# A change to a kernel

A Trainium2 kernel in raw Bass. Each change is traced through the code before it is run; then its result is given, and at the end why.

## The inputs

From the reference program:

~~~python
D_MODEL = 1024
BATCH = 1
SEQ = 512
DEPTH = 2
GRID_W = 64
CTX_LEN = 256
HEAD_DIM = 64
N_Q_HEADS = 8
N_KV_HEADS = 2
GQA_GROUP = N_Q_HEADS // N_KV_HEADS
ROPE_THETA = 10000.0
Q_BLOCK = 128
DN_HEADS = 4
DN_HEAD_DIM = 64
CONV_K = 5
HG_HEADS = 4
HG_HEAD_DIM = 64
CHUNK = 64
N_EXPERTS = 16
D_EXPERT = 1408
CAPACITY_FACTOR = 2
MOD_INIT = 0.5
ATTN_Q_W = N_Q_HEADS * HEAD_DIM
ATTN_KV_W = N_KV_HEADS * HEAD_DIM
DN_W = DN_HEADS * DN_HEAD_DIM
HG_W = HG_HEADS * HG_HEAD_DIM
IN_COLS = ATTN_Q_W + 2 * ATTN_KV_W + 4 * DN_W + 4 * DN_HEADS + 5 * HG_W
kernel_name = 'hybrid_prefix_dit_trunk'
_drawn_inputs = setup_inputs
def setup_inputs(seed: int = 0) -> dict:
    key = jax.random.key(seed)
    ks = jax.random.split(key, 20)
    f32 = jnp.float32
    def nrm(k, shape, scale):
        return jax.random.normal(k, shape, f32) * scale
    dt = jnp.exp(jax.random.uniform(ks[12], (DEPTH, 2, DN_HEADS), f32, math.log(1e-3), math.log(1e-1)))
    return {
        'x': nrm(ks[0], (BATCH, SEQ, D_MODEL), 1.0),
        'c': nrm(ks[1], (BATCH, D_MODEL), 1.0),
        'ctx': nrm(ks[2], (BATCH, CTX_LEN, D_MODEL), 1.0),
        'c_ctx': nrm(ks[3], (D_MODEL,), 1.0),
        'w_mod': nrm(ks[4], (DEPTH, D_MODEL, 6 * D_MODEL), MOD_INIT * D_MODEL ** -0.5),
        'b_mod': nrm(ks[5], (DEPTH, 6 * D_MODEL), 0.01),
        'w_in': nrm(ks[6], (DEPTH, D_MODEL, IN_COLS), D_MODEL ** -0.5),
        'w_out': nrm(ks[7], (DEPTH, D_MODEL, D_MODEL), D_MODEL ** -0.5),
        'attn_q_norm': 1.0 + nrm(ks[8], (DEPTH, HEAD_DIM), 0.1),
        'attn_k_norm': 1.0 + nrm(ks[9], (DEPTH, HEAD_DIM), 0.1),
        'dn_conv': nrm(ks[10], (DEPTH, CONV_K, 3 * DN_W), CONV_K ** -0.5),
        'dn_a_log': jnp.log(jax.random.uniform(ks[11], (DEPTH, 2, DN_HEADS), f32, 1.0, 16.0)),
        'dn_dt_bias': dt + jnp.log(-jnp.expm1(-dt)),
        'dn_norm': 1.0 + nrm(ks[13], (DEPTH, DN_HEAD_DIM), 0.1),
        'hg_lower_bounds': nrm(ks[14], (DEPTH, 2, HG_W), 0.1),
        'hg_norm': 1.0 + nrm(ks[15], (DEPTH, HG_HEAD_DIM), 0.1),
        'moe_router': nrm(ks[16], (DEPTH, D_MODEL, N_EXPERTS), D_MODEL ** -0.5),
        'moe_w_gate': nrm(ks[17], (DEPTH, N_EXPERTS, D_MODEL, D_EXPERT), D_MODEL ** -0.5),
        'moe_w_up': nrm(ks[18], (DEPTH, N_EXPERTS, D_MODEL, D_EXPERT), D_MODEL ** -0.5),
        'moe_w_down': nrm(ks[19], (DEPTH, N_EXPERTS, D_EXPERT, D_MODEL), D_EXPERT ** -0.5),
    }
def setup_inputs(seed=0):
    import zlib
    import numpy as np
    out = dict(_drawn_inputs(seed))
    spreads = {}
    factors = {'ctx': 2.798,
     'b_mod': 4.637,
     'attn_q_norm': 8.0,
     'attn_k_norm': 8.0,
     'dn_norm': 3.743,
     'hg_lower_bounds': 8.0,
     'hg_norm': 3.715}
    for name, (base, spread) in spreads.items():
        noise = np.random.default_rng([zlib.crc32(name.encode()), seed]).standard_normal(out[name].shape)
        drawn = base * np.exp(spread * noise) if base else spread * noise
        out[name] = jnp.asarray(drawn.astype(out[name].dtype))
    for name, factor in factors.items():
        out[name] = (out[name] * factor).astype(out[name].dtype)
    return out
~~~

## The kernel

This version passes the check below. Parts that the changes do not touch are left out, as marked.

~~~python
from contextlib import ExitStack
import concourse.bass as bass
from concourse import mybir
import numpy as np
F32 = mybir.dt.float32
F32R = mybir.dt.float32r
I32 = mybir.dt.int32
U32 = mybir.dt.uint32
ACT = mybir.ActivationFunctionType
ALU = mybir.AluOpType
AX = mybir.AxisListType.X
P = 128
DEPTH, D = 2, 1024
CTX, LAT = 256, 512
TOK = CTX + LAT
NT, NT_CTX, NT_LAT = TOK // P, CTX // P, LAT // P
KT = D // P
# ... lines 18 to 20 left out
CHUNK = 64
# ... lines 22 to 26 left out
NE, FF = 16, 1408
FT = FF // P
CAP_L, CAP_C = 2 * LAT // NE, 2 * CTX // NE
CAP = CAP_L + CAP_C
EPS = 1e-6
GRID_W = 64
# ... lines 33 to 36 left out
N_IN = 7 + 7 * DEPTH
N_FIRST = 5
LOADS = N_MOD + len(GROUPS) + 2
WRING = 2
X_AT = 43616
# ... lines 42 to 47 stand in the diff
CONST = {}
def _layout():
    at = 0
    for name, n in (("ident", 128), ("lvl0", 7 * 64), ("lvl1", 7 * 64), ("strict0", 128), ("strict1", 128),
                    ("incl0", 128), ("incl1", 128), ("chunkind", 256), ("causal0", 64), ("causal1", 64),
# ... lines 53 to 57 left out
def constants():
# ... lines 59 to 64 left out
    def put(name, a):
        at, n = CONST[name]
# ... lines 67 to 94 left out
    row, col = (t // GRID_W).astype(np.float32), (t % GRID_W).astype(np.float32)
# ... lines 96 to 103 left out
        self.sem, self.per_layer = sem, per_layer
    def n(self, layer, count):
        return layer * self.per_layer + count
def trunk_program(nc, t):
    ctx = ExitStack()
    with ctx:
        def sb(name, shape, dt=F32):
            return ctx.enter_context(nc.sbuf_tensor(name, shape, dt))
        def sem(name, per_layer=0):
            return Signal(ctx.enter_context(nc.semaphore(name)), per_layer)
# ... lines 114 to 136 left out
        eb = sb("eb", [P, NT, DNH])
        ec = sb("ec", [P, 2, NCH])
        rw = sb("rw", [P, DEPTH, KT, NE])
        affc = sb("affc", [P, NT_LAT, 48])
        row_of = sb("row_of", [CAP, NE], I32)
        w_of = sb("w_of", [CAP, NE])
        lmax = sb("lmax", [P, NT])
        selM = sb("selM", [2, CAP])
        arena_at = -(-nc.sbuf_base // 64) * 64
        arena = nc.alloc_sbuf_tensor_at("arena", [P, ARENA], F32, offset=arena_at)
        def share(name, at, *dims, dt=F32R):
            n = int(np.prod(dims))
            assert at + n <= ARENA
            v = nc.alloc_sbuf_tensor_at(name, [P, n], dt, offset=arena_at + 4 * at)[:, :]
            if len(dims) == 1:
                return v
            names = "abcde"[:len(dims)]
            return v.rearrange(f"p ({' '.join(names)}) -> p {' '.join(names)}", **dict(zip(names, dims)))
        ps = ctx.enter_context(nc.psum_tensor("ps", [P, 8, 512], F32))
# ... lines 156 to 163 left out
        def cst(name):
            at, n = CONST[name]
            return const[:, at:at + n]
        rows = view(42000, P)[0:84, :]
        ident = cst("ident")
# ... lines 169 to 194 left out
        S = view(9216, NCH, 2, HD)
# ... lines 196 to 223 left out
        gu = [share(f"gu{i}", 2 * FF * i, 2 * FF, dt=F32) for i in range(4)]
        gu_lo = [share(f"gu_lo{i}", 2 * FF * i, 2 * FF) for i in range(4)]
        down = share("down", 11264, FT, D, dt=F32)
        down_lo = share("down_lo", 11264, FT, D)
        hi = [share(f"hi{i}", at, 2 * FF) for i, at in enumerate((31616, 34432, X_AT, X_AT + 2 * FF))]
# ... lines 229 to 233 left out
        chosen = view(40512, CAP)
        weight = view(40608, CAP)
        affT = view(41824, TOK)
        xtok = view(22528, D)
        sg = view(24576, FF)
# ... lines 239 to 248 stand in the diff
        y_low = view(25984, D)
        s_gate = view(27392, FT, CAP_L)
        h2 = view(40384, FT, CAP_L)
        xn_rows = nc.dram_tensor("xn_rows", (TOK, D), F32, kind="Internal").ap()
        x_rows = nc.dram_tensor("x_rows", (TOK, D), F32, kind="Internal").ap()
# ... lines 254 to 361 left out
        x_out = sem("x_out", 16)
# ... lines 363 to 367 left out
        xtm = sem("xtm", 2 * NE)
        xe_w = sem("xe_w", 2 * NE)
        xe_a = sem("xe_a", NE)
        xe_p = sem("xe_p", NE)
        guld = [sem(f"guld{i}", 64 * NE) for i in range(4)]
        dld = [sem(f"dld{i}", 16 * NE) for i in range(3)]
        hi_a = sem("hi_a", USES * NE)
        lo_v = sem("lo_v", USES * NE)
        used = sem("used", USES * NE)
        gate_cp = sem("gate_cp")
        fold_g = sem("fold_g")
        sil_a = sem("sil_a")
        up_a = sem("up_a")
        up_v = sem("up_v")
        fold_u = sem("fold_u")
        y_sum = sem("y_sum")
        h2_v = sem("h2_v")
        hs_a = sem("hs_a")
# ... lines 386 to 391 stand in the diff
        hta = sem("hta")
        ye_v = sem("ye_v", 2 * NE + 1)
        act_step = sem("act_step")
        dve_step = sem("dve_step")
# ... lines 396 to 425 left out
        def sync_program(sp):
            for layer in range(DEPTH):
                for g, (src, n) in enumerate(loads(layer)):
                    k = layer * LOADS + g
                    if k >= WRING:
                        sp.wait_ge(wfree.sem, k - WRING + 1)
                    if g == N_MOD + len(GROUPS):
                        sp.wait_ge(houtv.sem, houtv.n(layer, 2 * len(out_tiles(layer))))
                    if layer and g == 0:
                        sp.wait_ge(used.sem, used.n(layer - 1, USES * NE))
                    if g == 2:
                        for r in range(2):
                            sp.dma_start(modrow[r:r + 1, :], t["b_mod"][layer:layer + 1, :]).then_inc(bmod.sem, 16)
# ... lines 439 to 441 left out
            sp.wait_ge(x_out.sem, x_out.n(DEPTH - 1, 16))
            sp.wait_ge(scat.sem, scat.n(DEPTH - 1, 16 * NE))
        def scalar_program(act):
# ... lines 445 to 463 left out
            nc.scalar.activation(rowsT[:, :], ps[:, 7, 0:84], ACT.Copy).then_inc(s_cond.sem, 1)
            nc.scalar.activation(condT[:, :], ps[:, 7, 68:84], ACT.Silu).then_inc(s_cond.sem, 1)
# ... lines 466 to 476 left out
        def act_norm(act, layer, which):
            act.wait_ge(s_in.sem, 16 * (N_IN - N_FIRST))
            if which == 0 and layer:
                act.wait_ge(scat.sem, scat.n(layer - 1, 16 * NE))
                act.wait_ge(used.sem, used.n(layer - 1, USES * NE))
# ... lines 482 to 489 left out
            if which == 1:
                rows_at, keep = (x_rows, NT) if layer < DEPTH - 1 else (t["out"][0], NT_LAT)
                act.dma_start(rows_at.rearrange("(i p) d -> p i d", p=P), x[:, NT - keep:NT, :]).then_inc(x_out.sem, 16)
# ... lines 493 to 536 left out
        def tensor_program(pe):
            pe.wait_ge(s_first.sem, 16 * N_FIRST)
            nc.tensor.transpose(ps[:, 7, 0:84], rows[:, :], ident[0:84, 0:84]).then_inc(s_rowsT.sem, 1)
# ... lines 540 to 550 left out
        def pe_mod(pe, layer):
            cT = condT[:, :].rearrange("p (v f) -> p f v", v=2)
            for g in range(N_MOD):
# ... lines 554 to 561 left out
                pe.sem_inc(wfree.sem, 1)
            pe.wait_ge(modadd.sem, modadd.n(layer, N_MOD))
            for m, part in enumerate((0, 1, 3, 4)):
                for f in range(KT):
                    c0 = part * D + f * P
                    at = 2 * (m * KT + f)
                    ins = nc.tensor.transpose(ps[:, 6, at:at + 2], modrow[0:2, c0:c0 + P], ident[0:2, 0:2])
            ins.then_inc(modT.sem, 1)
        def pe_norm(pe, layer, which):
            for f in range(KT):
# ... lines 572 to 577 left out
                for i in range(NT):
                    bank, c0 = (b, i * P) if i < NT_CTX else (b + 1, (i - NT_CTX) * P)
# ... lines 580 to 582 left out
        def pe_proj(pe, layer):
# ... lines 584 to 587 left out
            for u, (g, kind, a, seg, n) in enumerate(units):
# ... lines 589 to 592 left out
                for f in range(KT):
                    out = ps[:, u % 6, 0:n]
                    if kind == "T":
                        lhs, rhs = hT[:, f, a * P:(a + 1) * P], w[:, f, 0:n]
                    else:
                        c0 = (0, CTX)[seg]
                        lhs, rhs = w[:, f, a * P:(a + 1) * P], hT[:, f, c0:c0 + n]
                    ins = nc.tensor.matmul(out, lhsT=lhs, rhs=rhs, start=(f == 0), stop=(f == KT - 1))
                ins.then_inc(proj.sem, 1)
                if u + 1 == len(units) or units[u + 1][0] != g:
                    pe.wait_ge(proj.sem, proj.n(layer, u + 1))
                    pe.sem_inc(wfree.sem, 1)
        def vector_program(dve):
# ... lines 606 to 614 left out
            nc.vector.tensor_tensor(lbw[:, 2, :], b1, lbw[:, 0, :], ALU.subtract).then_inc(s_setup.sem, 1)
# ... lines 616 to 633 left out
        def dve_mod(dve, layer):
            dve.wait_ge(bmod.sem, bmod.n(layer, 32))
            for g in range(N_MOD):
                dve.wait_ge(modmm.sem, modmm.n(layer, g + 1))
                row = modrow[0:2, g * 512:(g + 1) * 512]
# ... lines 639 to 643 left out
                nc.vector.tensor_tensor(dst, ps[0:2, g % 2, :], row, ALU.add).then_inc(modadd.sem, 1)
# ... lines 645 to 757 left out
        def act_attention(act, layer):
            for p in range(5):
# ... lines 760 to 762 left out
                nc.scalar.activation(qkT[:, p, 512:768], ps[:, b + 1, 0:256], ACT.Copy).then_inc(qktev.sem, 1)
# ... lines 764 to 773 left out
            for u in range(attn_units(layer)):
# ... lines 775 to 781 left out
                nc.scalar.activation(probT[u % 2][:, 0:na * P], ps[:, 4, 0:na * P], ACT.Copy).then_inc(pt_a.sem, 1)
# ... lines 783 to 967 left out
                def outputs(i):
                    dve.wait_ge(avm.sem, avm.n(layer, base_o + outs.index(i) + 1))
                    yd = ycat[:, i, 512:768]
                    ot = otmp[:, i].rearrange("p h t -> p (h t)")
                    src = ps[:, 4 + i % 2, 0:256]
                    if d == 0:
                        nc.vector.tensor_tensor(yd, ot, src, ALU.add).then_inc(outv.sem, 1)
                    else:
                        link(nc.vector.tensor_tensor(ot, ot, src, ALU.add))
                        nc.vector.tensor_tensor(yd, yd, ot, ALU.add).then_inc(outv.sem, 1)
# ... lines 978 to 1004 left out
        def act_deltanet(act, layer):
# ... lines 1006 to 1030 left out
            for d in range(2):
# ... lines 1032 to 1041 left out
                for level in range(1, LEVELS):
                    for i in range(NT):
# ... lines 1044 to 1048 left out
                        nc.scalar.activation(Um[:, i], ps[:, 6 + i % 2, 0:256].rearrange("p (h t) -> p h t", h=4),
                                             ACT.Copy).then_inc(uev.sem, 1)
# ... lines 1051 to 1054 left out
                for i in range(NT):
                    act.wait_ge(gmm.sem, gmm.n(layer, base + i + 1))
                    act.wait_ge(gev_v.sem, gev_v.n(layer, base + i + 1))
                    for par in range(2):
                        bank = 2 * (i % 2) + par
# ... lines 1060 to 1207 left out
        def dve_hgrn(dve, layer):
            V = hgt[:, :, 0:256]
            for d in range(2):
# ... lines 1211 to 1225 left out
                for j in range(2):
                    xs = Cc[:, j, :, off:off + CHUNK]
# ... lines 1228 to 1234 left out
                def distance(n):
# ... lines 1236 to 1240 left out
                    xs = Cc[:, j, :, off:off + CHUNK].rearrange("p c (b f h) -> p c b f h", f=2, h=h)
# ... lines 1242 to 1312 left out
        def act_hgrn(act, layer):
            for d in range(2):
# ... lines 1315 to 1337 left out
                for i in range(NT):
                    act.wait_ge(kett.sem, kett.n(layer, 6 * d + i + 1))
                    nc.scalar.activation(ket[:, i, :], ps[:, 6 + i % 2, 0:256], ACT.Copy).then_inc(ketev.sem, 1)
# ... lines 1341 to 1348 left out
        def pe_hgrn(pe, layer):
            pe.wait_ge(outv.sem, outv.n(layer, 2 * len(out_tiles(layer))))
            for d in range(2):
# ... lines 1352 to 1377 left out
                for i in range(NT):
# ... lines 1379 to 1381 left out
                    for par in range(2):
                        for h in range(DNH):
                            hb, pair = h % 2, h // 2
# ... lines 1385 to 1390 left out
                for n, i in enumerate(outs):
                    if n >= 2:
                        pe.wait_ge(houtv.sem, houtv.n(layer, len(outs) * d + n - 1))
                    for par in range(2):
                        c = 2 * i + par
                        for h in range(DNH):
                            hb, pair = h % 2, h // 2
# ... lines 1398 to 1405 left out
        def pe_out(pe, layer):
# ... lines 1407 to 1424 left out
            for g in range(2):
# ... lines 1426 to 1435 left out
                pe.sem_inc(wfree.sem, 1)
        def act_out(act, layer):
            for f in range(6):
# ... lines 1439 to 1442 left out
                nc.scalar.activation(yT[:, f, 512:768], ps[:, b + 1, 0:256], ACT.Copy).then_inc(yt_a.sem, 1)
# ... lines 1444 to 1448 left out
        def dve_out(dve, layer):
# ... lines 1450 to 1457 left out
            for u in range(2 * len(outs)):
# ... lines 1459 to 1462 left out
                    dve.wait_ge(wov.sem, wov.n(layer, u - 1))
                link(nc.vector.tensor_tensor(otmp2[u % 2], ps[:, u % 6, :], gbc[:, v, g * 512:g * 512 + 512], ALU.mult))
                xs = x[:, i, g * 512:g * 512 + 512]
                nc.vector.tensor_tensor(xs, xs, otmp2[u % 2], ALU.add).then_inc(wov.sem, 1)
# ... lines 1467 to 1474 stand in the diff
                    sp.dma_start(gu[k % 4][:, part * FF:(part + 1) * FF], src).then_inc(guld[k % 4].sem, 16)
            def downs(e, n):
# ... lines 1477 to 1483 stand in the diff
            for k in range(4):
                gate_up(0, k)
# ... lines 1486 to 1519 stand in the diff
            pe.wait_ge(hT_v.sem, hT_v.n(layer, 8))
            for bank, c0, n in ((6, CTX, LAT), (7, 0, CTX))[:2 if tiles[0] == 0 else 1]:
                for f in range(KT):
                    ins = nc.tensor.matmul(ps[0:NE, bank, 0:n], lhsT=rw[:, layer, f, :], rhs=hT2[:, f, c0:c0 + n],
                                           start=(f == 0), stop=(f == KT - 1))
# ... lines 1525 to 1544 left out
            def turn_x(e):
                pe.wait_ge(gath.sem, e * 16 + gath.n(layer, 16))
                pe.sem_inc(landed.sem, 1)
                for f in range(KT):
                    bank, c0 = (7, f * rows_e) if folded(layer) else (6 + f // 4, (f % 4) * P)
                    ins = nc.tensor.transpose(ps[:, bank, c0:c0 + rows_e], xtok[0:rows_e, f * P:(f + 1) * P],
# ... lines 1551 to 1579 stand in the diff
                                                       rhs=w[:, c0 + 512 * b:c0 + 512 * b + n],
# ... lines 1581 to 1593 stand in the diff
                                pe.wait_ge(hs_v.sem, e * 2 + hs_v.n(layer, ft // 8 + 1))
                            lhss = [hsplit[:, ft, :, :].rearrange("p a s -> p (a s)")]
                        elif stage == 0:
                            if ft % 4 == 0:
                                pe.wait_ge(hta.sem, e * 3 + hta.n(layer, ft // 4 + 1))
                                pe.wait_ge(hTl.sem, e * 3 + hTl.n(layer, ft // 4 + 1))
                            lhss = [hTm[:, ft, :], hTm_lo[:, ft, :]]
                        else:
                            lhss = [hTm[:, ft, :]]
# ... lines 1603 to 1627 stand in the diff
                        if ft == 4:
# ... lines 1629 to 1664 stand in the diff
                        for v, (n, c0) in enumerate(seqs):
                            bank, at = (7, f * rows_e) if folded(layer) else (6 + half, (f % 4) * P + c0)
                            ins = nc.scalar.activation(xe[:, f, c0:c0 + n], ps[:, bank, at:at + n],
                                                       ACT.Identity, scale=modC[:, 3, f, v:v + 1],
# ... lines 1669 to 1743 stand in the diff
            wide = 48 if both else NE
            nc.vector.memset(affc[:, :, :], -1.0)
            dve.sem_inc(ye_v.sem, 1)
            dve.wait_ge(logitT.sem, logitT.n(layer, 1))
# ... lines 1748 to 1752 left out
            nc.vector.tensor_copy(gateM[0:CAP, 512:1024], ps[0:CAP, 1, :]).then_inc(gm_v.sem, 1)
            t0, nt = tiles[0], len(tiles)
# ... lines 1755 to 1772 left out
            for r in range(CAP_L // 8):
                now, then = affA[r % 2][0:wide, :], affA[(r + 1) % 2][0:wide, :]
                top, at = best[0:wide, 8 * r:8 * r + 8], found[0:wide, 8 * r:8 * r + 8]
# ... lines 1776 to 1785 left out
            nc.vector.tensor_copy(weight[0:NE, 0:CAP_L], best[0:NE, :]).then_inc(picked.sem, 1)
            dve.wait_ge(turned.sem, turned.n(layer, 1))
            nc.vector.tensor_copy(w_of[0:rows_e, :], ps[0:rows_e, 4, NE:2 * NE])
            nc.vector.tensor_copy(row_of[0:rows_e, :], ps[0:rows_e, 4, 0:NE]).then_inc(routed.sem, 1)
# ... lines 1790 to 1800 stand in the diff
                if folded(layer):
                    for half in range(2):
                        cols = slice(512 * half, 512 * half + 512)
                        dve.wait_ge(ylow_a.sem, e * 2 + ylow_a.n(layer, half + 1))
                        link_e(nc.vector.tensor_tensor(y_low[0:rows_e, cols], y_low[0:rows_e, cols],
                                                       ps[0:rows_e, 3 + half, :], ALU.add), e, half)
# ... lines 1807 to 1864 stand in the diff
        def pool_program(pool):
            for layer in range(DEPTH):
                rows_e = expert_shape(layer)[2]
                xsplit = xsplit2 if folded(layer) else xsplit3
                table = x_rows if layer < DEPTH - 1 else t["out"][0]
                def gather(e):
                    nc.gpsimd.indirect_dma_start(
                        out=xtok[0:rows_e, :], out_offset=None, in_=xn_rows[:, :],
                        in_offset=bass.IndirectOffsetOnAxis(ap=row_of[0:rows_e, e:e + 1].bitcast(U32), axis=0)) \
# ... lines 1874 to 1880 stand in the diff
                pool.wait_ge(xn_out.sem, xn_out.n(layer, 16))
                gather(0)
                split_x(0)
                pool.wait_ge(xtm.sem, xtm.n(layer, 2))
                gather(1)
                pool.wait_ge(x_out.sem, x_out.n(layer, 16))
# ... lines 1887 to 1899 stand in the diff
        block.sync(sync_program)
        block.scalar(scalar_program)
        block.tensor(tensor_program)
        block.vector(vector_program)
# ... lines 1904 to 1920 left out
~~~

## The check

Each version is built for the chip and then run in the instruction-level simulator with its race detector on. The run must end, and the outputs must be finite and agree with the reference within bounds. A version can fail by a data race, a semaphore race, a deadlock, NaN or inf, wrong values, a read of memory that it has not written, or a refusal by the build. The simulator fills memory that was never written with NaN and refuses most reads of bytes that still belong to an earlier tile.

## Change 1, to the kernel above

~~~diff
--- before.py
+++ after.py
@@ -42,6 +42,7 @@
 ARENA = X_AT + NT * D
 USES = 16
 PAIRS = 8
+LEAD = 2
 DOWN_GROUPS = [(0, 2), (2, 4), (4, 6), (6, 7), (7, 8), (8, 9), (9, 10), (10, 11)]
 def out_tiles(layer):
     return range(NT_CTX if layer == DEPTH - 1 else 0, NT)
@@ -239,10 +240,10 @@
         xe = view(30208, KT, CAP)
         ye = view(39360, D)
         gateM = view(42592, D)
-        xsplit3 = share("xsplit3", 28672, KT, 2, CAP)
+        xsplit3 = [share(f"xsplit3_{i}", at, KT, 2, CAP) for i, at in enumerate((28672, 25984))]
         hTm = share("hTm", 37248, FT, CAP)
         hTm_lo = share("hTm_lo", 38304, FT, CAP)
-        xsplit2 = share("xsplit2", 28672, KT, 2, CAP_L)
+        xsplit2 = [share(f"xsplit2_{i}", at, KT, 2, CAP_L) for i, at in enumerate((28672, 23552))]
         hsplit = share("hsplit", 37248, FT, 2, CAP_L)
         up_c = sg
         gate_c = view(25984, FF)
@@ -386,6 +387,9 @@
         hs_v = sem("hs_v")
         ylow_a = sem("ylow_a")
         hTl = sem("hTl")
+        silu_table = sb("silu_table", [P, 1])
+        gu_free = sem("gu_free")
+        down_free = sem("down_free")
         h_a = sem("h_a")
         h_v = sem("h_v")
         htm = sem("htm")
@@ -1467,8 +1471,11 @@
         def sp_experts(sp, layer):
             wg, wu, wd = t["moe_w_gate"], t["moe_w_up"], t["moe_w_down"]
             def gate_up(e, k):
-                if k >= 4 or not isinstance(e, int) or e > 0:
-                    sp.wait_ge(used.sem, e * USES + used.n(layer, k - 3 if k >= 4 else k - 11))
+                if not isinstance(e, int) or e > 0:
+                    sp.wait_ge(used.sem, e * USES + used.n(layer, k - 3 if k >= 6 else k - 11))
+                    sp.sem_inc(gu_free.sem, 1)
+                elif k >= 4:
+                    sp.wait_ge(used.sem, used.n(layer, k - 3))
                 for part in range(2):
                     m, row = divmod(2 * k + part, KT)
                     src = (wg, wu)[m][layer, bass.ds(e, 1), row * P:(row + 1) * P, :].rearrange("e p n -> p (e n)")
@@ -1477,7 +1484,8 @@
                 r0, r1 = 4 * n, min(4 * n + 4, FT)
                 if not isinstance(e, int) or e > 0:
                     last = max(d for d, (a, _) in enumerate(DOWN_GROUPS) if a < r1)
-                    sp.wait_ge(used.sem, e * USES + used.n(layer, PAIRS + last + 1 - USES))
+                    sp.wait_ge(used.sem, e * USES + used.n(layer, LEAD + PAIRS + last + 1 - USES))
+                    sp.sem_inc(down_free.sem, 1)
                 src = wd[layer, bass.ds(e, 1), r0 * P:r1 * P, :].rearrange("e (r p) n -> p (e r) n", p=P)
                 sp.dma_start(down[:, r0:r1, :], src).then_inc(dld[n].sem, 16)
             sp.wait_ge(wov.sem, wov.n(layer, 2 * len(out_tiles(layer))))
@@ -1486,34 +1494,46 @@
             sp.wait_ge(logit.sem, logit.n(layer, 1))
             for n in range(3):
                 downs(0, n)
-            for k in range(4, 8):
+            for k in range(4, PAIRS):
                 gate_up(0, k)
-            with sp.Fori(1, NE) as e:
-                for k in range(4):
+            gate_up(1, 0)
+            gate_up(1, 1)
+            with sp.Fori(1, NE - 1) as e:
+                for k in range(2, PAIRS):
                     gate_up(e, k)
+                gate_up(e + 1, 0)
+                gate_up(e + 1, 1)
                 for n in range(3):
                     downs(e, n)
-                for k in range(4, 8):
-                    gate_up(e, k)
+            for k in range(2, PAIRS):
+                gate_up(NE - 1, k)
+            for n in range(3):
+                downs(NE - 1, n)
         def expert_shape(layer):
             tiles = list(out_tiles(layer))
             seqs = [(CAP_L, 0), (CAP_C, CAP_L)][:1 if layer == DEPTH - 1 else 2]
             return tiles, seqs, sum(cap for cap, _ in seqs)
         def folded(layer):
             return layer == DEPTH - 1
-        def hi_part(u):
-            n = 2 * FF if u < PAIRS else (DOWN_GROUPS[u - PAIRS][1] - DOWN_GROUPS[u - PAIRS][0]) * D
-            return hi[u % 4][:, 0:n]
-        def whole(u):
-            if u < PAIRS:
-                return gu[u % 4]
-            r0, r1 = DOWN_GROUPS[u - PAIRS]
+        def use(p, is_last=False):
+            return p + LEAD - (2 if is_last and p >= PAIRS else 0)
+        def pair(p):
+            return (p + 2) % PAIRS
+        def hi_part(p, is_last):
+            n = 2 * FF if p < PAIRS else (DOWN_GROUPS[p - PAIRS][1] - DOWN_GROUPS[p - PAIRS][0]) * D
+            return hi[use(p, is_last) % 4][:, 0:n]
+        def whole(p):
+            if p < PAIRS:
+                return gu[pair(p) % 4]
+            r0, r1 = DOWN_GROUPS[p - PAIRS]
             return down[:, r0:r1, :].rearrange("p r d -> p (r d)")
-        def lo_part(u):
-            if u < PAIRS:
-                return gu_lo[u % 4]
-            r0, r1 = DOWN_GROUPS[u - PAIRS]
+        def lo_part(p):
+            if p < PAIRS:
+                return gu_lo[pair(p) % 4]
+            r0, r1 = DOWN_GROUPS[p - PAIRS]
             return down_lo[:, r0:r1, :].rearrange("p r d -> p (r d)")
+        def steps(a, b, is_last):
+            return [p for p in range(a, b) if not (is_last and p in (6, 7))]
         def pe_experts(pe, layer):
             tiles, seqs, rows_e = expert_shape(layer)
             pe.wait_ge(hT_a.sem, hT_a.n(layer, 8))
@@ -1551,29 +1571,31 @@
                                               ident[0:rows_e, 0:rows_e])
                     if f % 4 == 3:
                         ins.then_inc(xtm.sem, 1)
-            def gate_up(e, u):
-                if u == 0:
-                    pe.wait_ge(xe_p.sem, e + xe_p.n(layer, 1))
-                if u == 4:
-                    pe.wait_ge(ye_v.sem, e * 2 + ye_v.n(layer, 1))
-                pe.wait_ge(hi_a.sem, e * USES + hi_a.n(layer, u + 1))
-                m = u // 4
+            def gate_up(e, p, par, is_last):
+                k = pair(p)
+                xs = (xsplit2 if folded(layer) else xsplit3)[par if p < 6 else 1 - par]
+                if k == 0:
+                    pe.wait_ge(xe_p.sem, e + xe_p.n(layer, 2 if p == 6 else 1))
+                    if p == 6 and not folded(layer):
+                        pe.wait_ge(h_a.sem, e * 3 + h_a.n(layer, 3))
+                pe.wait_ge(hi_a.sem, e * USES + hi_a.n(layer, use(p, is_last) + 1))
+                m = k // 4
                 parts = [(0, 0), (1, 0), (0, 1)]
                 if folded(layer):
                     parts = [(None, 0), (None, 1)]
                 for stage in range(2):
                     if stage == 1:
-                        pe.wait_ge(lo_v.sem, e * USES + lo_v.n(layer, u + 1))
-                    w = (hi_part(u), lo_part(u))[stage]
-                    for item in (2 * u, 2 * u + 1):
+                        pe.wait_ge(lo_v.sem, e * USES + lo_v.n(layer, use(p, is_last) + 1))
+                    w = (hi_part(p, is_last), lo_part(p))[stage]
+                    for item in (2 * k, 2 * k + 1):
                         row, c0 = item % KT, (item % 2) * FF
                         for x_part, w_part in parts:
                             if w_part != stage:
                                 continue
                             if folded(layer):
-                                lhs = xsplit2[:, row, :, :].rearrange("p a s -> p (a s)")
+                                lhs = xs[:, row, :, :].rearrange("p a s -> p (a s)")
                             else:
-                                lhs = xsplit3[:, row, x_part, :]
+                                lhs = xs[:, row, x_part, :]
                             for b in range(3):
                                 n = min(512, FF - 512 * b)
                                 ins = nc.tensor.matmul(ps[0:lhs.shape[1], 3 * m + b, 0:n], lhsT=lhs,
@@ -1581,13 +1603,14 @@
                                                        start=(row == 0 and stage == 0 and not x_part),
                                                        stop=(row == KT - 1 and stage == 1))
                 ins.then_inc(used.sem, 1)
-            def downs(e, u):
-                r0, r1 = DOWN_GROUPS[u - PAIRS]
-                pe.wait_ge(hi_a.sem, e * USES + hi_a.n(layer, u + 1))
+            y_bank = 3 if folded(layer) else 6
+            def downs(e, p, is_last):
+                r0, r1 = DOWN_GROUPS[p - PAIRS]
+                pe.wait_ge(hi_a.sem, e * USES + hi_a.n(layer, use(p, is_last) + 1))
                 for stage in range(2):
                     if stage == 1:
-                        pe.wait_ge(lo_v.sem, e * USES + lo_v.n(layer, u + 1))
-                    w = (hi_part(u), lo_part(u))[stage]
+                        pe.wait_ge(lo_v.sem, e * USES + lo_v.n(layer, use(p, is_last) + 1))
+                    w = (hi_part(p, is_last), lo_part(p))[stage]
                     for ft in range(r0, r1):
                         if folded(layer):
                             if stage == 0 and ft % 8 == 0:
@@ -1603,25 +1626,18 @@
                         for n, lhs in enumerate(lhss):
                             for half in range(2):
                                 c0 = (ft - r0) * D + half * 512
-                                ins = nc.tensor.matmul(ps[0:lhs.shape[1], 3 + half, :], lhsT=lhs, rhs=w[:, c0:c0 + 512],
+                                ins = nc.tensor.matmul(ps[0:lhs.shape[1], y_bank + half, :], lhsT=lhs,
+                                                       rhs=w[:, c0:c0 + 512],
                                                        start=(ft == 0 and stage == 0 and n == 0),
                                                        stop=(ft == FT - 1 and stage == 1))
                 ins.then_inc(used.sem, 1)
-            def fold(source, ft, bank):
-                nc.tensor.matmul(ps[:, bank, (ft % 8) * CAP_L:(ft % 8 + 1) * CAP_L], lhsT=source[:, ft * P:(ft + 1) * P],
-                                 rhs=cst("ident64"), start=True, stop=True) \
+            def fold(source, ft):
+                nc.tensor.matmul(ps[:, 6 + ft // 8, (ft % 8) * CAP_L:(ft % 8 + 1) * CAP_L],
+                                 lhsT=source[:, ft * P:(ft + 1) * P], rhs=cst("ident64"), start=True, stop=True) \
                     .then_inc((fold_g if source is gate_c else fold_u).sem, 1)
-            def expert(e, is_last):
-                for u in range(PAIRS):
-                    if folded(layer) and u == 6:
-                        pe.wait_ge(gate_cp.sem, e * 3 + gate_cp.n(layer, 3))
-                        for ft in range(FT):
-                            fold(gate_c, ft, 6 + ft // 8)
-                    gate_up(e, u)
+            def turn_h(e):
                 if folded(layer):
-                    if not is_last:
-                        pe.wait_ge(sil_a.sem, e * 2 + sil_a.n(layer, 2))
-                        turn_x(e + 1)
+                    pe.wait_ge(sil_a.sem, e * 2 + sil_a.n(layer, 2))
                     for ft in range(FT):
                         if ft == 0:
                             pe.wait_ge(up_a.sem, e * 2 + up_a.n(layer, 1))
@@ -1629,36 +1645,60 @@
                             pe.wait_ge(up_v.sem, e + up_v.n(layer, 1))
                         if ft == 8:
                             pe.wait_ge(up_a.sem, e * 2 + up_a.n(layer, 2))
-                        fold(up_c, ft, ft // 8)
-                else:
-                    for b in range(3):
-                        pe.wait_ge(h_v.sem, e * 3 + h_v.n(layer, b + 1))
-                        for ft in range(4 * b, min(4 * b + 4, FT)):
-                            ins = nc.tensor.transpose(ps[:, b, (ft % 4) * CAP:(ft % 4 + 1) * CAP],
-                                                      sg[0:CAP, ft * P:(ft + 1) * P], ident[0:CAP, 0:CAP])
-                        ins.then_inc(htm.sem, 1)
-                    if not is_last:
-                        turn_x(e + 1)
-                for u in range(PAIRS, USES):
-                    downs(e, u)
+                        fold(up_c, ft)
+                    return
+                for b in range(3):
+                    pe.wait_ge(h_v.sem, e * 3 + h_v.n(layer, b + 1))
+                    for ft in range(4 * b, min(4 * b + 4, FT)):
+                        ins = nc.tensor.transpose(ps[:, 3 + b, (ft % 4) * CAP:(ft % 4 + 1) * CAP],
+                                                  sg[0:CAP, ft * P:(ft + 1) * P], ident[0:CAP, 0:CAP])
+                    ins.then_inc(htm.sem, 1)
+            def expert(e, par, is_last):
+                if folded(layer) and not is_last:
+                    turn_x(e + 1)
+                for p in range(6):
+                    if p == 2:
+                        pe.wait_ge(ye_v.sem, e * 2 + ye_v.n(layer, 1))
+                        if not folded(layer) and not is_last:
+                            turn_x(e + 1)
+                    if folded(layer) and p == 4:
+                        pe.wait_ge(gate_cp.sem, e * 3 + gate_cp.n(layer, 3))
+                        if not is_last:
+                            pe.wait_ge(xe_w.sem, e * 2 + xe_w.n(layer, 4))
+                        for ft in range(FT):
+                            fold(gate_c, ft)
+                    gate_up(e, p, par, is_last)
+                if not is_last:
+                    gate_up(e, 6, par, is_last)
+                turn_h(e)
+                if not is_last:
+                    gate_up(e, 7, par, is_last)
+                for p in range(PAIRS, USES):
+                    downs(e, p, is_last)
             turn_x(0)
-            with pe.Fori(0, NE - 1) as e:
-                expert(e, False)
-            expert(NE - 1, True)
+            gate_up(0, -2, 0, False)
+            gate_up(0, -1, 0, False)
+            with pe.Fori(0, NE - 2, 2) as e:
+                expert(e, 0, False)
+                expert(e + 1, 1, False)
+            expert(NE - 2, 0, False)
+            expert(NE - 1, 1, True)
         def act_experts(act, layer):
             tiles, seqs, rows_e = expert_shape(layer)
             xsplit = xsplit2 if folded(layer) else xsplit3
-            def high(e, u):
-                if u < PAIRS:
-                    act.wait_ge(guld[u % 4].sem, e * 64 + guld[u % 4].n(layer, 32 * (u // 4 + 1)))
+            def high(e, p, is_last=False):
+                if p < PAIRS:
+                    k = pair(p)
+                    act.wait_ge(guld[k % 4].sem,
+                                e * 64 + guld[k % 4].n(layer, 32 * (k // 4 + 1) + (64 if p >= 6 else 0)))
                 else:
-                    r0 = DOWN_GROUPS[u - PAIRS][0]
+                    r0 = DOWN_GROUPS[p - PAIRS][0]
                     if r0 % 4 == 0:
                         act.wait_ge(dld[r0 // 4].sem, e * 16 + dld[r0 // 4].n(layer, 16))
-                if u > 3 or not isinstance(e, int) or e > 0:
-                    act.wait_ge(used.sem, e * USES + used.n(layer, u - 3))
-                nc.scalar.activation(hi_part(u), whole(u), ACT.Copy).then_inc(hi_a.sem, 1)
-            def gathered(e):
+                if use(p) > 3 or not isinstance(e, int) or e > 0:
+                    act.wait_ge(used.sem, e * USES + used.n(layer, use(p, is_last) - 3))
+                nc.scalar.activation(hi_part(p, is_last), whole(p), ACT.Copy).then_inc(hi_a.sem, 1)
+            def gathered(e, par):
                 for half in range(2):
                     act.wait_ge(xtm.sem, e * 2 + xtm.n(layer, 2 if folded(layer) else half + 1))
                     for f in range(4 * half, 4 * half + 4):
@@ -1669,75 +1709,81 @@
                                                        bias=modC[:, 2, f, v:v + 1])
                     ins.then_inc(xe_w.sem, 1)
                 act.wait_ge(xe_w.sem, e * 2 + xe_w.n(layer, 2))
-                nc.scalar.activation(xsplit[:, :, 0, :], xe[:, :, 0:rows_e], ACT.Copy).then_inc(xe_a.sem, 1)
-            def expert(e, is_last):
+                nc.scalar.activation(xsplit[par][:, :, 0, :], xe[:, :, 0:rows_e], ACT.Copy).then_inc(xe_a.sem, 1)
+            def expert(e, par, is_last):
                 cols = [slice(512 * b, min(512 * b + 512, FF)) for b in range(3)]
-                high(e, 4)
-                high(e, 5)
+                for p in range(2, 5):
+                    high(e, p, is_last)
                 if folded(layer):
+                    if not is_last:
+                        gathered(e + 1, 1 - par)
                     if not isinstance(e, int) or e > 0:
                         act.wait_ge(ye_v.sem, e * 2 + ye_v.n(layer, 1))
-                    act.wait_ge(used.sem, e * USES + used.n(layer, 4))
+                    act.wait_ge(used.sem, e * USES + used.n(layer, use(1) + 1))
                     for b in range(3):
                         n = cols[b].stop - cols[b].start
                         nc.scalar.activation(gate_c[:, cols[b]], ps[:, b, 0:n], ACT.Copy).then_inc(gate_cp.sem, 1)
-                    high(e, 6)
-                    high(e, 7)
+                    for p in steps(5, 7, is_last):
+                        high(e, p, is_last)
                     for half, (f0, f1) in enumerate(((0, 8), (8, FT))):
                         act.wait_ge(fold_g.sem, e * FT + fold_g.n(layer, f1))
                         nc.scalar.activation(s_gate[:, f0:f1, :].rearrange("p f s -> p (f s)"),
                                              ps[:, 6 + half, 0:(f1 - f0) * CAP_L], ACT.Silu).then_inc(sil_a.sem, 1)
-                    high(e, 8)
-                    high(e, 9)
-                    act.wait_ge(used.sem, e * USES + used.n(layer, PAIRS))
+                    for p in steps(7, 9, is_last):
+                        high(e, p, is_last)
+                    act.wait_ge(used.sem, e * USES + used.n(layer, use(5) + 1))
                     for b in (0, 2):
                         n = cols[b].stop - cols[b].start
                         nc.scalar.activation(up_c[:, cols[b]], ps[:, 3 + b, 0:n], ACT.Copy).then_inc(up_a.sem, 1)
-                    if not is_last:
-                        gathered(e + 1)
+                    high(e, 9, is_last)
                     for half, (f0, f1) in enumerate(((0, 8), (8, FT))):
                         act.wait_ge(h2_v.sem, e * 2 + h2_v.n(layer, half + 1))
                         nc.scalar.activation(hsplit[:, f0:f1, 0, :], h2[:, f0:f1, :], ACT.Copy).then_inc(hs_a.sem, 1)
-                    for u in range(10, USES):
-                        high(e, u)
-                    act.wait_ge(used.sem, e * USES + used.n(layer, USES))
+                    for p in range(10, USES):
+                        high(e, p, is_last)
+                    act.wait_ge(used.sem, e * USES + used.n(layer, use(USES - 1, is_last) + 1))
                     for half in range(2):
                         nc.scalar.activation(y_low[0:CAP_L, half * 512:half * 512 + 512], ps[CAP_L:2 * CAP_L, 3 + half, :],
                                              ACT.Copy).then_inc(ylow_a.sem, 1)
                 else:
-                    act.wait_ge(used.sem, e * USES + used.n(layer, 4))
+                    high(e, 5, is_last)
+                    act.wait_ge(used.sem, e * USES + used.n(layer, use(1) + 1))
                     for b in range(3):
                         n = cols[b].stop - cols[b].start
                         nc.scalar.activation(sg[0:rows_e, cols[b]], ps[0:rows_e, b, 0:n], ACT.Silu).then_inc(h_a.sem, 1)
-                    for u in range(6, 11):
-                        high(e, u)
+                    for p in steps(6, 7, is_last):
+                        high(e, p, is_last)
+                    if not is_last:
+                        gathered(e + 1, 1 - par)
+                    for p in steps(7, 10, is_last):
+                        high(e, p, is_last)
                     for b in range(3):
                         act.wait_ge(htm.sem, e * 3 + htm.n(layer, b + 1))
                         nt = min(4, FT - 4 * b)
                         nc.scalar.activation(hTm[:, 4 * b:4 * b + nt, :],
-                                             ps[:, b, 0:nt * CAP].rearrange("p (f c) -> p f c", c=CAP),
+                                             ps[:, 3 + b, 0:nt * CAP].rearrange("p (f c) -> p f c", c=CAP),
                                              ACT.Copy).then_inc(hta.sem, 1)
-                    high(e, 11)
-                    if not is_last:
-                        gathered(e + 1)
-                    for u in range(12, USES):
-                        high(e, u)
+                    for p in range(10, USES):
+                        high(e, p, is_last)
                 if not is_last:
-                    for u in range(4):
-                        high(e + 1, u)
+                    high(e + 1, 0)
+                    high(e + 1, 1)
             act.wait_ge(aff_v.sem, aff_v.n(layer, 1))
             if tiles[0] == 0:
                 nc.scalar.activation(affc[:, 0:NT_CTX, 32:48], affc[:, 0:NT_CTX, 32:48], ACT.Exp)
             nc.scalar.activation(affc[:, :, 0:NE], affc[:, :, 0:NE], ACT.Exp).then_inc(aff_a.sem, 1)
+            high(0, -2)
+            high(0, -1)
+            act.wait_ge(x_out.sem, x_out.n(layer, 16))
             high(0, 0)
             high(0, 1)
-            act.wait_ge(x_out.sem, x_out.n(layer, 16))
-            high(0, 2)
-            high(0, 3)
-            gathered(0)
-            with act.Fori(0, NE - 1) as e:
-                expert(e, False)
-            expert(NE - 1, True)
+            gathered(0, 0)
+            with act.Fori(0, NE - 2, 2) as e:
+                nc.scalar.activation(silu_table[:, :], ident[:, 0:1], ACT.Silu)
+                expert(e, 0, False)
+                expert(e + 1, 1, False)
+            expert(NE - 2, 0, False)
+            expert(NE - 1, 1, True)
         def dve_choose(dve, layer):
             tiles, seqs, rows_e = expert_shape(layer)
             both = tiles[0] == 0
@@ -1790,11 +1836,11 @@
         def dve_experts(dve, layer):
             tiles, seqs, rows_e = expert_shape(layer)
             dve_choose(dve, layer)
-            def low(e, u):
-                dve.wait_ge(hi_a.sem, e * USES + hi_a.n(layer, u + 1))
-                nc.vector.tensor_tensor(lo_part(u), whole(u), hi_part(u).bitcast(F32), ALU.subtract) \
+            def low(e, p, is_last=False):
+                dve.wait_ge(hi_a.sem, e * USES + hi_a.n(layer, use(p, is_last) + 1))
+                nc.vector.tensor_tensor(lo_part(p), whole(p), hi_part(p, is_last).bitcast(F32), ALU.subtract) \
                     .then_inc(lo_v.sem, 1)
-            def outputs(e):
+            def outputs(e, is_last):
                 if not isinstance(e, int) or e > 0:
                     dve.wait_ge(ye_free.sem, e + ye_free.n(layer, 1))
                 w = w_of[0:rows_e, bass.ds(e, 1)]
@@ -1807,58 +1853,53 @@
                         nc.vector.scalar_tensor_tensor(ye[0:rows_e, cols], y_low[0:rows_e, cols], w,
                                                        gateM[0:rows_e, cols], ALU.mult, ALU.mult).then_inc(ye_v.sem, 1)
                 else:
-                    dve.wait_ge(used.sem, e * USES + used.n(layer, USES))
+                    dve.wait_ge(used.sem, e * USES + used.n(layer, use(USES - 1, is_last) + 1))
                     for half in range(2):
                         cols = slice(512 * half, 512 * half + 512)
-                        nc.vector.scalar_tensor_tensor(ye[0:rows_e, cols], ps[0:rows_e, 3 + half, :], w,
+                        nc.vector.scalar_tensor_tensor(ye[0:rows_e, cols], ps[0:rows_e, 6 + half, :], w,
                                                        gateM[0:rows_e, cols], ALU.mult, ALU.mult).then_inc(ye_v.sem, 1)
             def link_e(ins, e, half):
                 ins.then_inc(y_sum.sem, 1)
                 dve.wait_ge(y_sum.sem, e * 2 + y_sum.n(layer, half + 1))
             def expert(e, is_last):
                 cols = [slice(512 * b, min(512 * b + 512, FF)) for b in range(3)]
-                for u in range(4, 10):
-                    low(e, u)
-                dve.wait_ge(used.sem, e * USES + used.n(layer, PAIRS))
+                for p in steps(2, 9, is_last):
+                    low(e, p, is_last)
+                dve.wait_ge(used.sem, e * USES + used.n(layer, use(5) + 1))
                 if folded(layer):
                     nc.vector.tensor_copy(up_c[:, cols[1]], ps[:, 4, :]).then_inc(up_v.sem, 1)
+                    low(e, 9, is_last)
                     dve.wait_ge(sil_a.sem, e * 2 + sil_a.n(layer, 2))
                     for half, (f0, f1) in enumerate(((0, 8), (8, FT))):
                         dve.wait_ge(fold_u.sem, e * FT + fold_u.n(layer, f1))
                         nc.vector.tensor_tensor(h2[:, f0:f1, :], s_gate[:, f0:f1, :],
-                                                ps[:, half, 0:(f1 - f0) * CAP_L].rearrange("p (f s) -> p f s", s=CAP_L),
+                                                ps[:, 6 + half, 0:(f1 - f0) * CAP_L].rearrange("p (f s) -> p f s", s=CAP_L),
                                                 ALU.mult).then_inc(h2_v.sem, 1)
                     for half, (f0, f1) in enumerate(((0, 8), (8, FT))):
                         dve.wait_ge(hs_a.sem, e * 2 + hs_a.n(layer, half + 1))
                         nc.vector.tensor_tensor(hsplit[:, f0:f1, 1, :], h2[:, f0:f1, :],
                                                 hsplit[:, f0:f1, 0, :].bitcast(F32), ALU.subtract).then_inc(hs_v.sem, 1)
-                    low(e, 10)
-                    low(e, 11)
                 else:
                     for b in range(3):
                         n = cols[b].stop - cols[b].start
                         dve.wait_ge(h_a.sem, e * 3 + h_a.n(layer, b + 1))
                         nc.vector.tensor_tensor(sg[0:rows_e, cols[b]], sg[0:rows_e, cols[b]], ps[0:rows_e, 3 + b, 0:n],
                                                 ALU.mult).then_inc(h_v.sem, 1)
-                    low(e, 10)
+                    low(e, 9, is_last)
                     for b in range(3):
                         dve.wait_ge(hta.sem, e * 3 + hta.n(layer, b + 1))
                         nt = min(4, FT - 4 * b)
                         nc.vector.tensor_tensor(hTm_lo[:, 4 * b:4 * b + nt, :],
-                                                ps[:, b, 0:nt * CAP].rearrange("p (f c) -> p f c", c=CAP),
+                                                ps[:, 3 + b, 0:nt * CAP].rearrange("p (f c) -> p f c", c=CAP),
                                                 hTm[:, 4 * b:4 * b + nt, :].bitcast(F32), ALU.subtract).then_inc(hTl.sem, 1)
-                    low(e, 11)
-                for u in range(12, USES):
-                    low(e, u)
+                for p in range(10, USES):
+                    low(e, p, is_last)
                 if not is_last:
                     low(e + 1, 0)
                     low(e + 1, 1)
-                outputs(e)
-                if not is_last:
-                    low(e + 1, 2)
-                    low(e + 1, 3)
-            for u in range(4):
-                low(0, u)
+                outputs(e, is_last)
+            for p in range(-2, 2):
+                low(0, p)
             with dve.Fori(0, NE - 1) as e:
                 expert(e, False)
             expert(NE - 1, True)
@@ -1874,7 +1915,8 @@
                         .then_inc(gath.sem, 16)
                 def split_x(e):
                     pool.wait_ge(xe_a.sem, xe_a.n(layer, e + 1))
-                    nc.gpsimd.tensor_tensor(xsplit[:, :, 1, :], xe[:, :, 0:rows_e], xsplit[:, :, 0, :].bitcast(F32),
+                    xs = xsplit[e % 2]
+                    nc.gpsimd.tensor_tensor(xs[:, :, 1, :], xe[:, :, 0:rows_e], xs[:, :, 0, :].bitcast(F32),
                                             ALU.subtract).then_inc(xe_p.sem, 1)
                 pool.sem_inc(ye_free.sem, 1)
                 pool.wait_ge(routed.sem, routed.n(layer, 1))
@@ -1887,13 +1929,13 @@
                 for e in range(NE):
                     if e + 1 < NE:
                         split_x(e + 1)
+                    if e + 2 < NE:
+                        pool.wait_ge(xtm.sem, xtm.n(layer, 2 * e + 4))
+                        gather(e + 2)
                     pool.wait_ge(ye_v.sem, ye_v.n(layer, 2 * e + 3))
                     nc.gpsimd.indirect_dma_start(
                         out=table, out_offset=bass.IndirectOffsetOnAxis(ap=row_of[0:rows_e, e:e + 1].bitcast(U32), axis=0),
                         in_=ye[0:rows_e, :], in_offset=None, compute_op=ALU.add).then_inc(scat.sem, 16)
-                    if e + 2 < NE:
-                        pool.wait_ge(xtm.sem, xtm.n(layer, 2 * e + 4))
-                        gather(e + 2)
                     pool.wait_ge(scat.sem, scat.n(layer, 16 * e + 16))
                     pool.sem_inc(ye_free.sem, 1)
         block = ctx.enter_context(nc.Block())
~~~

### Trace

**1. The diff in order.**
- `LEAD = 2`.
- `xsplit3` becomes a pair at words 28672 and 25984; `xsplit2` a pair at 28672 and 23552.
- New `silu_table` (4 bytes per partition) and semaphores `gu_free`, `down_free`.
- SP: new `used` counts for `gu` and `down`, `Fori(1, NE - 1)`, and k=0,1 of the next expert loaded one trip early.
- Helpers `use`, `pair`, `steps`; `hi` slot is use % 4, `gu` slot is k % 4.
- PE: k=0,1 of expert e+1 run as p=6,7 of expert e. `turn_x` is earlier, transposes go to banks 3-5, unfolded downs to 6,7, folds to 6,7. Loops step by 2.
- ACT and DVE: reordered `high`, `low`, `gathered`.
- Pool: `xsplit[e % 2]`; `gather(e + 2)` precedes the scatter.

**2. Arena bytes, in words.** Unfolded halves are 8·2·96 = 1536 words: 28672..30208 and 25984..27520. `sg` ends at 24576+1408 = 25984. `gate_c`, `y_low` and `s_gate` share the second range but serve only the folded layer. Folded halves are 1024 words: 28672..29696 and 23552..24576, between `xtok` (ends 23552) and `sg`. Lines 229 to 233 hide further views. The first write of a second half is `gathered(1)`, which follows `routed` through Pool and `xe_p`, so routing scratch is finished by then.

**3. Numbering of uses.** The prologue gives uses 0,1. Expert 0 gives p=0..15 as 2..17; expert 1 starts at 16+2 = 18. Expert 15 gives p=0..5 as 2..7 and downs as 8..15, since `use` subtracts 2. Total: 2 + 15·16 + 14 = 256 = `USES * NE`. ACT and DVE produce in the same order: `steps` drops 6,7 only in the last expert. The counts agree.

**4. Are `gu` slots freed correctly?**
- k=0..3 overwrite k+4 of e-1, use (k+4)-16, count k-11.
- k=4,5 overwrite k=0,1 of e, which ran as uses -8,-7; the count again is k-11.
- k=6,7 overwrite uses 2,3, count k-3.
- For e=0, k=4..7 wait for 1..4.

`k - 3 if k >= 6 else k - 11` matches. SP loads 2..7 of expert e and 0,1 of e+1; the last trip e=14 reaches expert 15, and the tail adds its k=2..7. ACT's `guld` target adds 64 for p>=6, the right expert.

**5. `down`.** n=0 gives last=1 and count 2+8+2-16 = -4, so (e-1)·16+12: p=9 is use 11. n=1 gives -1, p=12. n=2 gives +2, p=15. All are exact. Because `downs(e)` is issued after `gate_up(e+1,1)`, could SP wait on itself? That wait is e·16+6, p=3 of expert e, which needs no down weights of e. No cycle.

**6. `hi` ring.** Use u waits for count u-3, meaning use u-4 is done. Last expert's p=8 is use 8, slot 0, waits for 5. Prologue uses 0,1 take 31616 and 34432; use 2, at `X_AT`, follows the `x_out` wait. The ring holds.

**7. `xsplit` halves and `xe`.** Expert e with par reads its half for p<6 and 1-par for p=6,7. Act overwrites 1-par after `xtm` of e+1. PE issues that `turn_x` after all of e-1, whose p<6 were the last readers of that half. PE had also waited on `xe_p` for expert e, so Pool has finished `xe`. Pool indexes (e+1)%2, the same half. `xe_p.n(layer, 2)` at p=6 covers both of its parts.

**8. PSUM, unfolded.** Banks 0-2: p=6 starts a new gate sum; `h_a` count e·3+3 shows ACT has read the old one. Banks 3-5: transposes wait for `h_v` per bank; next use at p=2 follows the `hta` and `hTl` waits of downs. Banks 6,7: `turn_x(e + 1)` follows `ye_v` e·2+1, after DVE's read of e-1. Downs follow `xe_p`, which follows `xe_w`, so ACT's reads are over. The open gate sum in 0-2 shares no bank with transposes or downs, so no start flag clears it.

**9. PSUM, folded.** `turn_x(e+1)` writes bank 7 at the expert's start. DVE's last read there was `h2` of e-1, followed by the `hs_v` PE waited for. Gate folds into 6,7 wait for `gate_cp` 3 and `xe_w` e·2+4. Up folds wait for `sil_a` 2, `up_a`, `up_v`. Gate p=6 writes 0-2 after `gate_cp`. Downs in 3,4 come after the up copies were waited on. At p=2 `ye_v` closes the reads of banks 3,4. ACT and DVE never hold one bank together: ACT copies 3 and 5 while DVE copies 4; `ylow_a` orders the final reads.

**10. Folded SBUF.** `gate_c` overlays `y_low`: ACT waits for `ye_v` e·2+1 before writing `gate_c`, and `y_low` is written after all downs. That same wait also puts DVE's `s_gate` read behind it.

**11. Deadlock, unfolded middle trip.** ACT: high 2-5, silu, high 6 (needs p=2), `gathered`, high 7,8,9 (need p=3,4,5), `hta`. DVE: low 2..8, used 8, `h_v`, low 9, `hTl`, low 10... PE p=2 needs outputs(e-1), which precede low 2 on DVE. PE p=6 needs split_x(e+1), while Pool waits on nothing later first. `turn_h` needs `h_v`, then p=7, for which hi and lo exist. high(10) needs p=6 and high(11) p=7. high(e+1,0) needs count e·16+15, p=12. All can advance.

**12. Deadlock, folded.** High 4 needs p=0; `gathered` needs the `turn_x` at the expert's start. High 6 needs p=2. Silu needs folds at p=4, whose `xe_w` is already produced. High 8 needs p=4. Up copies need p=5, high 9 p=5, then `h2_v`. DVE's low 9 needs high 9, issued before `hs_a`. The last expert's high 8 needs count 5 only. No loop.

**13. Pool.** `gather(e + 2)` waits for `xtm` 2e+4, so PE has consumed `xtok`; turn_x(e+1) also consumed the earlier `gath` count, leaving one gather outstanding. It reads `xn_rows` while the scatter touches `table`, on another semaphore.

**14. `silu_table`.** ACT alone writes it, nobody reads it, and `ident` is loaded long before. It is allocated after the fixed-offset arena; whether the allocator places it past the arena is not printed. Its 4 bytes and the total space also cannot be decided here. `gu_free` reaches 120 per layer, with no waiter.

**15. Weighing.** No fault is found. The riskiest new access is p=6 writing banks 0-2 before expert e is finished; `h_a` e·3+3, or `gate_cp` in the folded layer, closes it. The remaining doubts are `silu_table`'s placement and the hidden views. The forecast is a pass.

Verdict before the run: it passes the check (chance of passing: 82 in 100).

### Result

The version failed with a data race.

~~~text
RaceCondition: Single-core race (core 0)
WRITE(silu_table) without proper synchronization with prior op WRITE(gu_lo0_54) which is DVE instruction #1174, but this WRITE is only synchronized with DVE instructions through #1173.
Prior Instruction I-18573 : DVE TensorTensor wait:S[hi_a]>=1 out=[dt.float32r@gu_lo0_54_set:[[2816, 128], [1, 2816]]] in=[dt.float32@gu0_50_set:[[2816, 128], [1, 2816]], dt.float32@hi0_60_set:[[2816, 128], [1, 2816]]] op=AluOpType.subtract  update:S[lo_v]++1
Current Instruction I-1631 : ACT Activation out=[dt.float32@silu_table_set:[[1, 128], [1, 1]]] in=[dt.float32@const_set:[[2816, 128], [1, 1]], 0, 1, 0] func=ActivationFunctionType.Silu 
~~~

## Trying a fix

The ACT Silu at the head of the `Fori` trip writes `silu_table`; the prior DVE TensorTensor, instruction #1174, writes `gu_lo0`. ACT is synchronized only through #1173. Both names meet in memory: `arena_at` is taken from `nc.sbuf_base`, and `share` puts `gu_lo0` at word 0 of the arena. The likely reason is that `alloc_sbuf_tensor_at` leaves that base where it was, so the change's later `sb("silu_table", [P, 1])` gets bytes at the start of the arena. Step 14 left this placement open. A wait would end the race but still let the dummy write damage a low weight part. The scratch word needs bytes of its own, and allocating it before `arena_at` is computed gives it those. No other printed `sb` call follows the arena.

~~~diff
--- before.py
+++ after.py
@@ -144,4 +144,5 @@
         lmax = sb("lmax", [P, NT])
         selM = sb("selM", [2, CAP])
+        silu_table = sb("silu_table", [P, 1])
         arena_at = -(-nc.sbuf_base // 64) * 64
         arena = nc.alloc_sbuf_tensor_at("arena", [P, ARENA], F32, offset=arena_at)
@@ -388,5 +389,4 @@
         ylow_a = sem("ylow_a")
         hTl = sem("hTl")
-        silu_table = sb("silu_table", [P, 1])
         gu_free = sem("gu_free")
         down_free = sem("down_free")
~~~

With `silu_table` allocated before `arena_at` is rounded up, the arena starts beyond it and no `share` view covers the word. Only ACT writes it, and nobody reads it. The arena may move up by one 64-byte step; the full space total is not printed, so a refusal for space is possible. A fault in the reordered experts could also have been hidden behind this early race, though the counts traced hold. A pass is more likely than not. Chance of passing: 82 in 100.

The patched version passed the check.

The run confirms that allocating `silu_table` before `arena_at` removes the race and that the space suffices; the patched version was not run on a chip. It does not show how the allocator treats placed ranges. The patch cures the overlap, adds no wait and gives up no part of the change. The two hunks move one declaration and form one repair, and the printed code shows no other place to mend.

## Why change 1 failed

A tensor placed at an explicit offset did not reserve its range against later `sb` calls. That rule comes from the message read with the printed lines, and the passing run agrees with it. Before the change, every printed `sb` tensor was declared ahead of `arena_at`, so the arena began beyond all of them.

On a chip the engines run unsynchronized, so the stray write can replace a low part that PE multiplies, or be overwritten harmlessly; harm is possible (not run).

The trace in hindsight. Step 14 is wrong. It says "ACT alone writes it, nobody reads it", which assumes private bytes, then admits that "whether the allocator places it past the arena is not printed" and leaves that open. Step 15 repeats the doubt and still forecasts a pass. The printed code pointed to the fault: what is declared after the arena in the other printed lines is placed explicitly, is PSUM or DRAM, or is a semaphore. The new tensor alone breaks that order. Had the overlap been taken up, ACT's printed waits before the loop would have shown no `lo_v` wait.

Step 14's `gu_free` total of 120 per layer is right, though not derived there: `gate_up(0, k)` adds nothing, `gate_up(1, 0)` and `gate_up(1, 1)` add 2, the loop adds 14·8 = 112, the tail 6, so 120 holds.

To carry over. When a change adds an automatically placed tensor to a kernel that carves an arena at an offset taken from the allocator's base, check that its declaration precedes the line that computes that offset; otherwise treat its bytes as possibly the arena's.
